# A change to a kernel

A Trainium2 kernel in Tile. Each change is traced through the code before it is run; then its result is given, and at the end why.

## The inputs

From the reference program:

~~~python
D_MODEL = 1024
BATCH = 1
SEQ = 512
DEPTH = 1
GRID_W = 64
CTX_LEN = 256
N_MIXERS = 2
EPS = 1e-6
GLA_HEADS = 4
GLA_KDIM = D_MODEL // 2
GLA_VDIM = D_MODEL
GLA_KHEAD = GLA_KDIM // GLA_HEADS
GLA_VHEAD = GLA_VDIM // GLA_HEADS
GLA_GATE_RANK = 16
GLA_GATE_NORM = 16.0
GLA_CHUNK = 64
POOL_WINDOWS = (2, 4, 8, 16)
POOL_GROUP = D_MODEL // len(POOL_WINDOWS)
N_EXPERTS = 16
N_EXPERT_GROUPS = 4
EXPERTS_PER_GROUP = N_EXPERTS // N_EXPERT_GROUPS
TOP_K = 2
D_EXPERT = D_MODEL // 2
kernel_name = 'hybrid_gla_pool_moe_prefix_dit'
_drawn_inputs = setup_inputs
def setup_inputs(seed: int = 0) -> dict:
    key = jax.random.key(seed)
    ks = jax.random.split(key, 24)
    n_gla = len(range(0, DEPTH, N_MIXERS))
    n_pool = len(range(1, DEPTH, N_MIXERS))
    f32 = jnp.float32
    def nrm(k, shape, fan):
        return jax.random.normal(k, shape, f32) * (fan ** -0.5)
    def rnd(k, shape, s):
        return jax.random.normal(k, shape, f32) * s
    return {
        'x': rnd(ks[0], (BATCH, SEQ, D_MODEL), 1.0),
        'c': rnd(ks[1], (BATCH, D_MODEL), 1.0),
        'ctx': rnd(ks[2], (BATCH, CTX_LEN, D_MODEL), 1.0),
        'c_ctx': rnd(ks[3], (D_MODEL,), 1.0),
        'norm1_g': 1.0 + rnd(ks[4], (DEPTH, D_MODEL), 0.02),
        'norm2_g': 1.0 + rnd(ks[5], (DEPTH, D_MODEL), 0.02),
        'w_mod': 0.5 * nrm(ks[6], (DEPTH, D_MODEL, 6 * D_MODEL), D_MODEL),
        'b_mod': rnd(ks[7], (DEPTH, 6 * D_MODEL), 0.02),
        'gla_w_in': nrm(ks[8], (n_gla, D_MODEL, 2 * GLA_KDIM + 2 * GLA_VDIM), D_MODEL),
        'gla_w_gate_a': nrm(ks[9], (n_gla, 2, D_MODEL, GLA_GATE_RANK), D_MODEL),
        'gla_w_gate_b': nrm(ks[10], (n_gla, 2, GLA_GATE_RANK, GLA_KDIM), GLA_GATE_RANK),
        'gla_b_gate': rnd(ks[11], (n_gla, 2, GLA_KDIM), 0.1),
        'gla_norm_g': 1.0 + rnd(ks[12], (n_gla, GLA_VHEAD), 0.02),
        'gla_w_out': nrm(ks[13], (n_gla, GLA_VDIM, D_MODEL), GLA_VDIM),
        'pool_w': nrm(ks[14], (n_pool, len(POOL_WINDOWS), POOL_GROUP, POOL_GROUP), POOL_GROUP),
        'pool_b': rnd(ks[15], (n_pool, len(POOL_WINDOWS), POOL_GROUP), 0.02),
        'pool_scale': 1.0 + rnd(ks[16], (n_pool, D_MODEL), 0.1),
        'w_router': nrm(ks[17], (D_MODEL, N_EXPERTS), D_MODEL),
        'b_router': rnd(ks[18], (N_EXPERTS,), 0.01),
        'w_gate_e': nrm(ks[19], (DEPTH, N_EXPERTS, D_MODEL, D_EXPERT), D_MODEL),
        'w_up_e': nrm(ks[20], (DEPTH, N_EXPERTS, D_MODEL, D_EXPERT), D_MODEL),
        'w_down_e': nrm(ks[21], (DEPTH, N_EXPERTS, D_EXPERT, D_MODEL), D_EXPERT),
        'final_g': 1.0 + rnd(ks[22], (D_MODEL,), 0.02),
    }
def setup_inputs(seed=0):
    import zlib
    import numpy as np
    out = dict(_drawn_inputs(seed))
    spreads = {}
    factors = {'c_ctx': 2.894,
     'norm1_g': 3.648,
     'gla_b_gate': 3.54,
     'gla_norm_g': 18.005,
     'final_g': 7.833,
     'norm2_g': 8.0,
     'b_router': 6.634}
    for name, (base, spread) in spreads.items():
        noise = np.random.default_rng([zlib.crc32(name.encode()), seed]).standard_normal(out[name].shape)
        drawn = base * np.exp(spread * noise) if base else spread * noise
        out[name] = jnp.asarray(drawn.astype(out[name].dtype))
    for name, factor in factors.items():
        out[name] = (out[name] * factor).astype(out[name].dtype)
    return out
~~~

## The kernel

This version passes the check below. Parts that the changes do not touch are left out, as marked.

~~~python
from contextlib import ExitStack
import concourse.bass as bass
import concourse.tile as tile
from concourse import mybir
from concourse._compat import with_exitstack
from concourse.masks import make_identity
F32 = mybir.dt.float32
F32R = mybir.dt.float32r
BF16 = mybir.dt.bfloat16
I32 = mybir.dt.int32
U8 = mybir.dt.uint8
AF = mybir.ActivationFunctionType
OP = mybir.AluOpType
AX = mybir.AxisListType
PSUM = bass.MemoryType.PSUM
P = 128
D = 1024
T = 512
TC = 256
NT = T // P
H = 4
EPS = 1e-6
GN = 1.0 / 16.0
QS = 128.0 ** -0.5
NE = 16
DE = 512
@with_exitstack
def dit_kernel(ctx: ExitStack, tc: tile.TileContext, I, out):
    nc = tc.nc
    V, S, G, PE = nc.vector, nc.scalar, nc.gpsimd, nc.tensor
    pool = lambda **k: ctx.enter_context(tc.tile_pool(**k))
# ... lines 32 to 38 left out
    def bank(p=None):
        p = p or pa
        return p.tile([P, 512], F32, tag="bk", name="bk")
    def mm3(o, ah, al, bh, bl, first, last):
        PE.matmul(o, ah, bh, start=first, stop=False)
        PE.matmul(o, ah, bl, start=False, stop=False)
        return PE.matmul(o, al, bh, start=False, stop=last)
    def split(hi, lo, full):
        S.copy(hi, full)
        return V.tensor_sub(lo, full, hi.bitcast(F32))
    S.preload_act_table_set("natural_log_exp_and_others")
    glctx = ExitStack()
    hctx = ExitStack()
    gl = glctx.enter_context(tc.tile_pool(name="gl", bufs=1))
    htc_pool = hctx.enter_context(tc.tile_pool(name="htc", bufs=1, side="right"))
    unit = lambda n, w=2048, dt=F32: gl.tile([P, w], dt, name=n)
    glt = lambda n, shape, dt=F32: gl.tile([P] + shape, dt, name=n)
    QQ, AA, A1 = unit("QQ", 4096), unit("AA", 4096), unit("A1")
    B = [unit("B0", 4096), cst.tile([P, 2048], F32, name="B1")]
    E0, F0 = unit("E0"), unit("F0")
    jk = gl.tile([P, 256], BF16, name="jk")
    KK = unit("KK", 4096)
    A = [KK[:, :2048], A1, QQ[:, :2048]]
# ... lines 62 to 65 left out
    raw = gl.tile([32, P], F32, name="raw")
# ... lines 67 to 69 left out
    ident = cst.tile([P, P], F32, name="ident")
# ... lines 71 to 78 left out
    wk = [stg.tile([P, 4, 512], F32, tag="st", name="st") for _ in range(2)]
    CH = [(0, 1), (1, 1), (2, 2), (4, 2), (6, 2)]
    wmA = []
    def load_mod(ch):
        k0, nk = CH[ch]
        wmA.append([wmb[ch][:, s * 1024:s * 1024 + 1024] if nk == 1 else wmb[(2 * ch - 2 + s) % 6] for s in range(2)])
        for s in range(2):
            wmA[ch][s] = wmA[ch][s].rearrange("p (k n) -> p k n", k=8)
            nc.sync.dma_start(wmA[ch][s], wm[:, :, s * 1024 + k0 * P:s * 1024 + (k0 + nk) * P])
        if ch != 1:
            k0 -= k0 % 2
            nc.sync.dma_start(wk[k0 // 4][:, k0 % 4:k0 % 4 + 2], win[:, k0:k0 + 2, 512:1024])
# ... lines 91 to 95 left out
    S.activation(sg, cc, AF.Exp, scale=-1.0)
# ... lines 97 to 103 left out
    def polish(y, v, t, n):
        for _ in range(n):
            V.tensor_mul(t, y, y)
            V.scalar_tensor_tensor(t, t, -0.5, v, op0=OP.mult, op1=OP.mult)
            V.scalar_tensor_tensor(y, t, 1.5, y, op0=OP.add, op1=OP.mult)
    epsc = cst.tile([P, 1], F32, name="epsc")
    V.memset(epsc, EPS)
    def rsqrt(y, ss, n, inv, tag, bias=EPS, act=True, between=None):
        v, t = (rs.tile([P, n], F32, tag=tag + x, name="rs" + x) for x in "vt")
        V.tensor_scalar(v, ss, inv, bias, op0=OP.mult, op1=OP.add)
        if act:
            l = rs.tile([P, n], F32, tag=tag + "l", name="rsl")
            S.activation(l, ss, AF.Ln, scale=inv, bias=epsc if bias is EPS else bias)
            S.activation(y, l, AF.Exp, scale=-0.5)
            if between:
                between()
            polish(y, v, t, 1)
        else:
            h = rs.tile([P, n], I32, tag=tag + "h", name="rsh")
# ... lines 123 to 128 left out
    fh, fl = (htl.tile([P, 6, T], F32R, name=n) for n in ("fh", "fl"))
    fx = htl.tile([P, 2, 2, T], F32R, name="fx")
    HK = (0, 1, 2, 3, 4, 6)
# ... lines 132 to 138 left out
    ng = cst.tile([P, 2], F32, name="ng")
    V.tensor_scalar(ng, vecs[:, 24:26], 0.5, None, op0=OP.mult)
    sh1, a1 = glt("sh1", [8, 2]), glt("a1", [8, 2])
    hhc, hlc = ([f[:, kt] for kt in range(8)] for f in (htc_pool.tile([P, 8, TC], F32R, name=n) for n in ("hhc", "hlc")))
# ... lines 143 to 146 left out
        for kt in range(8):
# ... lines 148 to 180 left out
    for ch, (k0, nk) in enumerate(CH):
        if ch:
            modulate(ch)
        for kt in range(k0, k0 + nk):
            for v, (hh, hl) in enumerate(((hhl, hll), (hhc, hlc))):
                f = xT[1 - v][:, kt]
                V.tensor_scalar(f, f, a1[:, kt, v:v + 1], sh1[:, kt, v:v + 1], op0=OP.mult, op1=OP.add)
                split(hh[kt], hl[kt], f)
    mrd = dram.tile([8, 512], F32, name="mrd")
    h2d = dram.tile([T, D], F32, name="h2d")
    accd = dram.tile([T + P, D], F32, name="accd")
# ... lines 192 to 195 left out
    def mod2(stage):
        h_, kt = divmod(m2[0], 8)
# ... lines 198 to 203 left out
        st = stage if stage is not None else stg.tile([P, 4, 512], F32, tag="st", name="st")
# ... lines 205 to 210 left out
    def mod2_row(h_):
        pm = bank()
        for c4 in range(4):
            PE.matmul(pm[32 * c4:32 * c4 + 32, :], ones32, m2[1 + h_][:, c4], start=True, stop=True, tile_position=(0, 32 * c4))
        V.tensor_add(mrow, mrow, pm)
        for c4 in range(4):
            G.dma_start(mrd[4 * h_ + c4:4 * h_ + c4 + 1, :], mrow[32 * c4:32 * c4 + 1, :])
    bg = []
    def adv(b):
        while b > 0 and bg:
            c = next(bg[0], None)
            if c is None:
                bg.pop(0)
            else:
                b -= c
    def load_w(src, k0):
        t = stg.tile([P, 4, 512], F32, tag="st", name="st")
        nc.sync.dma_start(t, src[:, k0:k0 + 4])
        return t
    cvs = [[cst.tile([P, 2, 512], F32R, name=n + str(k)) for n in ("wh", "wl")] for k in range(2)]
    cv2 = [gl.tile([P, 2, 512], F32R, name=n + "2") for n in ("wh", "wl")]
# ... lines 232 to 234 left out
    def conv(st):
        w = cvs.pop(0)
        cvs.append(w)
        if halves[0]:
            for k in range(2):
                S.copy(w[0][:, k], st[:, k])
                mark[0] = V.tensor_sub(w[1][:, k], st[:, k], w[0][:, k].bitcast(F32))
        else:
            mark[0] = split(w[0], w[1], st)
        return w
    def proj(col, lat_w, ctx_t, lat_t, sts=None, budget=0.0, mods=()):
        nl = 4 if (lat_w or lat_t) else 0
        ps = [bank() for _ in range(nl + (2 if ctx_t else 0))]
        for u in range(2):
            st = sts[u] if sts else load_w(win[:, :, col:col + 512], 4 * u)
            for k2 in range(2):
                wh, wl = conv(st[:, 2 * k2:2 * k2 + 2])
                for k in range(2):
                    kt = 4 * u + 2 * k2 + k
                    for n in range(nl):
                        if lat_w:
                            mm3(ps[n], wh[:, k, n * P:(n + 1) * P], wl[:, k, n * P:(n + 1) * P],
                                hhl[kt], hll[kt], kt == 0, kt == 7)
                        else:
                            mm3(ps[n], hhl[kt][:, n * P:(n + 1) * P], hll[kt][:, n * P:(n + 1) * P],
                                wh[:, k], wl[:, k], kt == 0, kt == 7)
                    for n in range(2 if ctx_t else 0):
                        mm3(ps[nl + n], hhc[kt][:, n * P:(n + 1) * P], hlc[kt][:, n * P:(n + 1) * P],
                            wh[:, k], wl[:, k], kt == 0, kt == 7)
                adv(budget)
# ... lines 265 to 270 left out
    KV, QV = (a.rearrange("p (h s t) -> p h s t", h=4, s=2) for a in (KK, QQ))
    KF, KB, QB, QF = KV[:, :, 0], KV[:, :, 1], QV[:, :, 0], QV[:, :, 1]
# ... lines 273 to 303 left out
    lz = [gl.tile([P, 768], F32R, name="lz0"), cv2[1].rearrange("p k n -> p (k n)")[:, 0:768]]
# ... lines 305 to 313 left out
    AV = AA.rearrange("p (z h t) -> p z h t", z=2, h=4)
    gtmp = E0.rearrange("p (s n) -> p s n", s=4)
    slot = [0]
    def gate(ps, dst, sh):
        tmp = gtmp[:, slot[0] % 4]
        slot[0] += 1
        if sh is not None:
            tmp = tmp.rearrange("p (a n) -> p a n", a=sh)
        S.activation(tmp, ps, AF.Abs)
        S.activation(tmp, tmp, AF.Exp, scale=-1.0)
        S.activation(tmp, tmp, AF.Ln, bias=1.0)
        V.scalar_tensor_tensor(dst, ps, 0.0, tmp, op0=OP.min, op1=OP.subtract)
# ... lines 326 to 343 left out
    def scans():
        for h in range(H):
            V.tensor_tensor_scan(GFc[:, h], smask, GFc[:, h], 0.0, op0=OP.mult, op1=OP.add)
            V.tensor_tensor_scan(GBc[:, h, 0:256], GBc[:, h, 0:256], smask, 0.0, op0=OP.add, op1=OP.mult)
            yield 0.7
# ... lines 349 to 356 left out
    def ctx_keys():
        V.tensor_scalar(tot16, GFc[:, :, 255], GN, None, op0=OP.mult)
        for h in range(H):
            S.activation(ec[:, 0, h], GFc[:, h], AF.Exp, scale=-GN, bias=tot16[:, h:h + 1])
        S.activation(ec[:, 1], GBc[:, :, 0:TC], AF.Exp, scale=GN)
        for z in range(2):
            for n in range(2):
                pt = bank(pb)
                for h in range(H):
                    PE.transpose(pt[:, h * P:(h + 1) * P], ec[:, z, h, n * P:(n + 1) * P], ident)
                V.tensor_mul(kcd[:, z, n], pt, kc[:, n])
                yield 0.6
# ... lines 369 to 380 left out
    def lvl_ps(Kt, Qt, off, w):
        ps = bank(pb)
        pv = ps[:, 0:8 * w].rearrange("p (a c i) -> p a c i", a=2, c=4)
        for a in range(2):
            for c in range(4):
                for q4 in range(4):
                    j0 = c * P + 32 * q4
                    i0 = c * P + (off(q4))
                    PE.matmul(pv[32 * q4:32 * q4 + 32, a, c], Kt(q4, a, j0), Qt(q4, a, i0),
                              start=True, stop=True, tile_position=(0, 32 * q4))
        return pv
    def both(v, h, t0, m):
        a = v[:, h, 0, t0:t0 + 32]
        return bass.AP(tensor=a.tensor, offset=a.offset, ap=[list(a.ap[0]), [2 * m, 16 // m], [512 + m, 2], [1, m]])
    EL = [E0, A1]
# ... lines 396 to 453 left out
    def row0():
        mod2_row(0)
        yield 0.5
# ... lines 457 to 469 left out
    srg = srp.tile([P, 4, 1024], F32, name="srg")
    half = lambda t, k: t[:, k * 1024:(k + 1) * 1024].rearrange("p (h e) -> p h e", h=4)
    SF = [half(A1, 0), half(AA, 0), half(AA, 2), half(F0, 0)]
    SB = [half(F0, 1), half(AA, 3), half(AA, 1), half(A1, 1)]
# ... lines 474 to 511 left out
    adv(1e9)
    tc.keep_in_program_order(S.preload_act_table_set("natural_log_exp_and_others"))
    wo = I["gla_w_out"][0].rearrange("(k p) n -> p k n", p=P)
    wou = [load_w(wo[:, :, 0:512], 4 * u) for u in range(2)]
    wou.append(B[1].rearrange("p (k n) -> p k n", k=4))
    nc.sync.dma_start(wou[2], wo[:, 0:4, 512:1024])
    for c in range(4):
        og = srg[:, c]
        ss = rs.tile([P, 4], F32, tag="oss", name="oss")
        rr = rs.tile([P, 4], F32, tag="orr", name="orr")
# ... lines 522 to 552 left out
    NO = 3
    su = [sm.tile([P, 2048], F32, name="su%d" % k) for k in range(9)]
    R = lambda n, shape, dt=F32: rt.tile([P] + shape, dt, name=n)
    NX, NY = 3, 2
    g1b = R("g1b", [D])
    xgb = [mo.tile([P, D], F32, tag="xg", name="xg", bufs=NX) for _ in range(NX)]
# ... lines 559 to 562 left out
    raw2 = rt.tile([24, P], F32, name="raw2")
# ... lines 564 to 569 left out
    n2b = mo.tile([P, D], F32, tag="t4", name="n2b", bufs=NY)
# ... lines 571 to 589 left out
    for kt in range(8):
# ... lines 591 to 595 left out
    PART = {"a": (0, 1), "b": (2, 3), "d": (4, 5)}
    wts = [{} for _ in range(NE)]
    def load_unit(u, e, s, hs=None):
        t = u[s] if s in u else free.pop(0)
        if t is None:
            t = stg.tile([P, 2048], F32, tag="st", name="st")
# ... lines 602 to 605 left out
        w = w[0, e] if isinstance(e, int) else w[0, bass.ds(e, 1)].rearrange("a k n -> (a k) n")
        h = range(kk) if hs is None else hs
        d = nc.sync.dma_start(t.rearrange("p (k n) -> p k n", k=kk)[:, h.start:h.stop],
                              w.rearrange("(k p) n -> p k n", p=P)[:, kk * v + h.start:kk * v + h.stop])
        if len(dmas) >= 3 and not isinstance(e, int):
            back = 2 if hs is not None or len(dmas) >= 88 else 3
            tc.add_manual_dep(d.ins, dmas[-back].ins.name, mybir.DependencyInfo(mybir.DependencyClass.Sync, mybir.DependencyReason.DATA), reason="queue depth")
        dmas.append(d)
        u[s] = t
    def load_part(u, e, part):
        for s in PART[part]:
            load_unit(u, e, s)
    def release(u, *us):
        free.extend(u.pop(s) for s in us)
        pump()
# ... lines 621 to 624 left out
    plg = pb.tile([P, 4, P], F32, tag="bk", name="plg")
    def oproj(ps, n, w, k, kt):
        mm3(ps, hhl[kt][:, n * P:(n + 1) * P], hll[kt][:, n * P:(n + 1) * P], w[0][:, k], w[1][:, k], kt == 0, kt == 7)
    def x1part(ps, n, hf, eng):
        sl = slice(hf * 512, hf * 512 + 512)
        xr = xrb[n]
        nc.sync.dma_start(xr, I["x"][0, n * P:(n + 1) * P, sl])
        V.tensor_mul(x1[:, n, sl], ps, g1b[:, sl])
        eng.tensor_add(x1[:, n, sl], x1[:, n, sl], xr)
        S.activation(mo.tile([P, 512], BF16, tag="ohx", name="jk2", bufs=NO), x1[:, n, sl], AF.Square, accum_out=ss2[:, n, hf:hf + 1])
    def turn(n, hf, eng=None):
        pt = bank().rearrange("p (k t) -> p k t", k=4)
        for k in range(4):
            kt = 4 * hf + k
            PE.transpose(pt[:, k], x1[:, n, kt * P:(kt + 1) * P], ident)
        x1T[n] = mo.tile([P, DE], F32, tag="he", name="he", bufs=3).rearrange("p (k t) -> p k t", k=4)
        (V.tensor_copy if eng is V else S.copy)(x1T[n], pt)
    def logits(n, hf):
        for k in range(4):
            o, own = (plg3[32 * k:32 * k + 32], True) if n == 3 else (plg[32 * k:32 * k + 32, n], False)
            PE.matmul(o, wra[:, 4 * hf + k], x1T[n][:, k], start=own and hf == 0, stop=n > 1 and hf == 1, tile_position=(0, 32 * k))
# ... lines 646 to 649 left out
    wou.append(load_w(wo[:, :, 512:1024], 4))
    load_part(wts[0], 0, "a")
    load_part(wts[0], 0, "b")
    for k2 in range(4):
        w = first[k2] if k2 < 2 else wconv(2 * k2)
        if k2 == 3:
            with tc.issue_after(mark[0].ins):
                V.scalar_tensor_tensor(a2b, a2b, 1.0, n2b, op0=OP.add, op1=OP.mult)
        for k in range(2):
            for n in range(4):
                oproj(ps[n], n, w, k, 2 * k2 + k)
    load_part(wts[1], 1, "a")
    for n in range(4):
        x1part(ps[n], n, 0, G)
    ps = [bank() for _ in range(4)]
    V.tensor_scalar(ss2[:, :, 2:3], ss2[:, :, 0:1], 1.0 / D, EPS, op0=OP.mult, op1=OP.add)
    w = [wconv(8), wconv(10)]
    load_part(wts[0], 0, "d")
    cvs.append([fx[:, 0], fx[:, 1]])
    ea = [wts[0][x].rearrange("p (k n) -> p k n", k=4)[:, 2 * k2:2 * k2 + 2] for k2 in range(2) for x in PART["a"]]
    for g in range(4):
        for n in range(4):
# ... lines 672 to 680 left out
    NS = 2
    ND = NE - NS
    CAPS = [128] * NS + [192, 160, 128, 128, 112, 88, 80, 64, 64, 64, 64, 64, 32, 32]
# ... lines 684 to 726 left out
    NTL = len(tiles)
# ... lines 728 to 731 left out
    def ln_exp(n):
        V.tensor_scalar(rsv[:, n:n + 1], ss2[:, n, 1:2], 1.0 / D, ss2[:, n, 2:3], op0=OP.mult, op1=OP.add)
        S.activation(rstd2[:, n:n + 1], ss2[:, n, 1:2], AF.Ln, scale=1.0 / D, bias=ss2[:, n, 2:3])
        S.activation(rstd2[:, n:n + 1], rstd2[:, n:n + 1], AF.Exp, scale=-0.5)
    def refine(n):
        y, v, t = rstd2[:, n:n + 1], rsv[:, n:n + 1], lss
        V.tensor_scalar(t, y, y, v, op0=OP.mult, op1=OP.mult)
        V.tensor_scalar(t, t, -0.5, 1.5, op0=OP.mult, op1=OP.add)
        V.tensor_mul(y, y, t)
    def scaled(n, eng, *hs):
        if h2[n] is None:
            h2[n] = mo.tile([P, D], F32, tag="t4", name="h2", bufs=NY) if n < 3 else xgb[0]
        for h in hs:
            sl = slice(h * 512, h * 512 + 512)
            eng.tensor_mul(h2[n][:, sl], x1[:, n, sl], a2b[:, sl])
    def normed(n):
        V.scalar_tensor_tensor(h2[n], h2[n], rstd2[:, n:n + 1], sh2b, op0=OP.mult, op1=OP.add)
        nc.sync.dma_start(h2d[n * P:(n + 1) * P, :], h2[n])
    def second(n):
        x1part(ps[n], n, 1, V)
        nc.sync.dma_start(accd[n * P:(n + 1) * P, :], x1[:, n])
    def project(n, *ks):
        for kt in ks or range(4, 8):
            oproj(ps[n], n, w[kt // 2], kt % 2, kt)
    def score(n):
        PE.matmul(pf[n // 3][:, n], lgT[:, n * P:(n + 1) * P], sel16, start=True, stop=True)
    def add_bias(n):
        V.scalar_tensor_tensor(lg[:, n], pf[n // 3][:, n], rstd2[:, n:n + 1], lb, op0=OP.mult, op1=OP.add)
# ... lines 760 to 791 left out
    lgT = mo.tile([P, DE], F32, tag="he", name="he", bufs=3)
# ... lines 793 to 809 left out
    def warm(n):
        pw = bank(pb)
        for k in range(n):
            PE.matmul(pw, hhl[0][:, 0:P], hhl[0], start=k == 0, stop=k == n - 1)
# ... lines 814 to 836 left out
    V.tensor_reduce(gm, gr, axis=AX.X, op=OP.max)
    V.tensor_tensor(gr, gr, gm.unsqueeze(2).to_broadcast([P, 4, 4]), op=OP.is_equal)
    grb = gr.rearrange("p t g -> p (t g)").unsqueeze(2).to_broadcast([P, 16, 4])
    ohs = R("ohs", [4, NE], BF16)
    V.scalar_tensor_tensor(ohs.rearrange("p t (g e) -> p (t g) e", g=4), rk16, 1.5, grb, op0=OP.is_lt, op1=OP.mult)
    pp = bank(pb)[:, 0:5 * NE].rearrange("p (t e) -> p t e", t=5)
    PE.matmul(pp[:, 0:4], tri, ohs, start=True, stop=False)
    for t in range(3):
        PE.matmul(pp[:, t + 1:4], ones, ohs[:, t].unsqueeze(1).to_broadcast([P, 3 - t, NE]), start=False, stop=t == 2)
    for t in range(4):
        PE.matmul(pp[:, 4], ones, ohs[:, t], start=t == 0, stop=t == 3)
    zm = R("zm", [4, NE])
    cnt = R("cnt", [NE])
    V.scalar_tensor_tensor(zm, pp[:, 0:4], 1.0, ohs, op0=OP.add, op1=OP.mult)
    warm(2)
    hot = mo.tile([P, DE], F32, tag="he", name="hot", bufs=3).rearrange("p (t s) -> p t s", t=4)
    big1 = mo.tile([P, D], F32, tag="t4", name="big1", bufs=NY)
    for t in range(4):
        hotl = V.tensor_scalar(hot[:, t], iot[:, 0:P], zm[:, t, 0:1], rstd2[:, t:t + 1], op0=OP.is_equal, op1=OP.mult)
    def collect(k4):
        pt = bank().rearrange("p (k t) -> p k t", k=4)
        full = mo.tile([P, DE], F32, tag="he", name="full", bufs=3).rearrange("p (k t) -> p k t", k=4)
        for k in range(4):
            kt = 4 * k4 + k
            for t in range(4):
                m = PE.matmul(pt[:, k], x1[:, t, kt * P:(kt + 1) * P], hot[:, t], start=t == 0, stop=t == 3)
        for k in range(4):
            kt = 4 * k4 + k
            S.activation(full[:, k], pt[:, k], AF.Identity, scale=m2T[:, 8 + kt:9 + kt], bias=m2T[:, kt:kt + 1])
        return full, m
    collected = [collect(k4) for k4 in range(2)]
    ctx2.close()
    load_part(wts[1], 1, "b")
    load_part(wts[1], 1, "d")
    V.tensor_copy(cnt, pp[:, 4])
    gix, gix2, gsl = R("gix", [NTL], I32), R("gix2", [NTL], I32), R("gsl", [NTL])
    pis, ixf = R("pis", [NTL, 7]), R("ixf", [NTL])
    def index_of(c0, tiles, pos, vals, wide=False, two=False):
        n = len(tiles)
        cs = slice(c0, c0 + n)
        pi = bank()[:, 0:9 * n].rearrange("p (e v) -> p e v", v=9)
        pj = bank()[:, 0:9 * n].rearrange("p (e v) -> p e v", v=9) if two else pi
        hs = []
        for j, (e, o, w) in enumerate(tiles):
            h = mo.tile([P, 4, P], BF16, tag="ohx", name="ohx", bufs=NO)
            hs.append(h)
            it = iot[:, o:o + P] if w > 64 else (iot2 if w > 32 else iot4)[:, o // P]
            if two or wide:
                V.tensor_tensor(h, it.unsqueeze(1).to_broadcast([P, 4, P]), pos(e).unsqueeze(2).to_broadcast([P, 4, P]), op=OP.is_equal)
            else:
                for t in range(4):
                    V.tensor_scalar(h[:, t], it, pos(e)[:, t:t + 1], None, op0=OP.is_equal)
            m = 2 if two else 9
            for t in range(4):
                PE.matmul(pi[:, j, 0:m], h[:, t], vals(e)[:, t, 0:m], start=t == 0, stop=t == 3)
        x = ixf[:, cs]
        V.scalar_tensor_tensor(x, pi[:, :, 1], pid[:, 1:2], pid[:, 0:1].to_broadcast([P, n]), op0=OP.mult, op1=OP.add)
        def gates_of():
            q = pis[:, cs]
            V.tensor_copy(q, pj[:, :, 2:9])
            g = lambda s: q[:, :, s]
            for s in (0, 3):
                V.tensor_add(g(s), g(s), g(s + 1))
                V.tensor_add(g(s), g(s), g(s + 2))
            V.tensor_sub(g(3), g(3), g(0))
            V.tensor_mul(g(3), g(3), g(6))
            return V.tensor_add(gsl[:, cs], g(3), g(0))
        def second_part():
            for j, (e, _, _) in enumerate(tiles):
                for t in range(4):
                    PE.matmul(pj[:, j, 2:9], hs[j][:, t], vals(e)[:, t, 2:9], start=t == 0, stop=t == 3)
            return gates_of()
        if two:
            return V.tensor_add(gix[:, cs], pi[:, :, 0], x), second_part
        V.tensor_add(x, pi[:, :, 0], x)
        V.tensor_copy(gix[:, cs], x)
        quad = [int(w <= 32) for _, _, w in tiles]
        j0 = 0
        for j in range(1, n + 1):
            if j == n or quad[j] != quad[j0]:
                a = quad[j0]
                V.tensor_scalar(gix2[:, c0 + j0:c0 + j], ixf[:, c0 + j0:c0 + j], 2.0 + 2 * a, top[:, a:a + 1], op0=OP.mult, op1=OP.add)
                j0 = j
        return gates_of()
    vals = lambda e: rv[:, :, e]
    with tc.issue_after(collected[1][1].ins):
        last, rest = index_of(0, tiles[0:NS], lambda e: zm[:, :, e], vals, two=True)
    ctx2 = ExitStack()
    ctx2.enter_context(tc.issue_after(hotl.ins))
    cd = cnt[:, NS:NE]
    b3 = lambda a: a[:, 0:ND * ND].rearrange("p (a b) -> p a b", a=ND)
    rke, eidf, eid = R("rke", [NE]), R("eidf", [ND]), R("eid", [ND], I32)
    V.memset(rke[:, 0:NS], 0.0)
    f_, e_ = cd.unsqueeze(1).to_broadcast([P, ND, ND]), cd.unsqueeze(2).to_broadcast([P, ND, ND])
    V.tensor_tensor(b3(big2), f_, e_, op=OP.is_equal)
    V.tensor_tensor(b3(big1), f_, e_, op=OP.is_gt)
    V.tensor_mul(b3(big2), b3(big2), tlt[:, NS:NE, NS:NE])
    V.tensor_add(b3(big1), b3(big1), b3(big2))
    V.tensor_reduce(rke[:, NS:NE], b3(big1), axis=AX.X, op=OP.add)
    perm = R("perm", [ND, ND])
    V.tensor_tensor(perm, iof[:, 0:ND].unsqueeze(2).to_broadcast([P, ND, ND]),
                    rke[:, NS:NE].unsqueeze(1).to_broadcast([P, ND, ND]), op=OP.is_equal)
    V.tensor_mul(b3(big2), perm, iof[:, NS:NE].unsqueeze(1).to_broadcast([P, ND, ND]))
    V.tensor_reduce(eidf, b3(big2), axis=AX.X, op=OP.add)
    last = eidl = V.tensor_copy(eid, eidf)
    ctx2.close()
    for n in (2, 3):
        with tc.issue_after(eidl.ins):
            scaled(n, V, 0, 1)
            normed(n)
    zk, zp = R("zk", [4, ND]), R("zp", [4, ND])
    with tc.issue_after(last.ins):
        oh = R("oh", [2, 4, NE])
        for k in range(2):
            V.scalar_tensor_tensor(oh[:, k].rearrange("p t (g e) -> p (t g) e", g=4), rk16, float(k), grb, op0=OP.is_equal, op1=OP.mult)
    with tc.issue_after(last.ins):
        last = V.scalar_tensor_tensor(zk, oh[:, 1, :, NS:NE], 1024.0, zm[:, :, NS:NE], op0=OP.mult, op1=OP.add)
    def ranked():
        zz = big1[:, 0:4 * ND * ND].rearrange("p (t a b) -> p t a b", t=4, a=ND)
        V.tensor_mul(zz, zk.unsqueeze(2).to_broadcast([P, 4, ND, ND]), perm.unsqueeze(1).to_broadcast([P, 4, ND, ND]))
        V.tensor_reduce(zk, zz, axis=AX.X, op=OP.add)
        V.tensor_scalar(rv[:, :, NS:NE, 8], zk, 1000.0, None, op0=OP.is_gt)
        V.scalar_tensor_tensor(zp, rv[:, :, NS:NE, 8], -1024.0, zk, op0=OP.mult, op1=OP.add)
    def weights():
        wsel, wsum, gate = big2[:, 256:384].rearrange("p (k t e) -> p k t e", k=2, t=4), R("wsum", [4]), R("gate", [2, 4])
        G.tensor_mul(wsel, oh, sc.unsqueeze(1).to_broadcast([P, 2, 4, NE]))
        for n in (8, 4, 2, 1):
            G.tensor_add(wsel[:, :, :, 0:n], wsel[:, :, :, 0:n], wsel[:, :, :, n:2 * n])
        wk = wsel[:, :, :, 0]
        G.tensor_add(wsum, wk[:, 0], wk[:, 1])
        with tc.issue_after(last.ins):
            V.reciprocal(wsum, wsum)
        G.tensor_mul(gate, wk, wsum.unsqueeze(1).to_broadcast([P, 2, 4]))
        gsp = R("gsp", [2, 3, 4], BF16)
        for s in range(3):
            G.tensor_copy(gsp[:, :, s], gate)
            if s < 2:
                G.tensor_sub(gate, gate, gsp[:, :, s])
        S.copy(rv[:, :, :, 2:8], gsp.rearrange("p k s t -> p t (k s)").unsqueeze(2).to_broadcast([P, 4, NE, 6]))
        S.copy(rv[:, :, 0:NS, 8], oh[:, 1, :, 0:NS])
    halves[0] = False
    g2b = g1b
    nc.scalar.dma_start(g2b, rowb(3))
    fh, fl = (f.rearrange("p k t -> p (k t)") for f in (fh, fl))
    slots = [1, 0, 1]
    parts = lambda d, A: d.rearrange("r (a n) -> (r a) n", a=A)
    def gather(xg, src, idx, n):
        G.indirect_dma_start(out=xg, out_offset=None, in_=src, in_offset=bass.IndirectOffsetOnAxis(ap=idx, axis=0),
                             bounds_check=n - 1, oob_is_err=False)
    def scatter_add(dst, idx, y, n, err=True):
        G.indirect_dma_start(out=dst, out_offset=bass.IndirectOffsetOnAxis(ap=idx, axis=0), in_=y, in_offset=None,
                             bounds_check=n - 1, oob_is_err=err, compute_op=OP.add)
    def xbuf():
        slots[2] += 1
        return xgb[(slots[2] - 1) % NX]
    def areas():
        k = slots[0]
        slots[0] += 1
        return [f[:, (k % 2) * 1024:(k % 2) * 1024 + 1024] for f in (fh, fl)]
    def heareas():
        k = slots[1]
        slots[1] += 1
        return [f[:, 2048 + (k % 2) * 512:2560 + (k % 2) * 512] for f in (fh, fl)]
    class Tile_:
        def __init__(s, c, w):
            s.w = w
            s.idx, s.gs = gix[0:w, c:c + 1], gsl[0:w, c:c + 1]
            s.xg = xbuf()[0:w]
            gather(s.xg, h2d[:, :], s.idx, T)
        def xT(s):
            s.xh, s.xl = [f.rearrange("p (k t) -> p k t", k=8)[:, :, 0:s.w] for f in areas()]
            for k4 in range(2):
                pt = bank().rearrange("p (k t) -> p k t", k=4)
                for k in range(4):
                    kt = 4 * k4 + k
                    PE.transpose(pt[:, k, 0:s.w], s.xg[:, kt * P:(kt + 1) * P], ident[0:s.w, 0:s.w])
                sl = slice(4 * k4, 4 * k4 + 4)
                s.mark0 = split(s.xh[:, sl], s.xl[:, sl], pt[:, :, 0:s.w])
            s.pg, s.pu = bank()[0:s.w], bank()[0:s.w]
        def gu(s, kt, k, gw, uw):
            for o, (wh, wl) in ((s.pg, gw), (s.pu, uw)):
                s.last = mm3(o, s.xh[:, kt], s.xl[:, kt], wh[:, k], wl[:, k], kt == 0, kt == 7)
        def act(s):
            s.he = mo.tile([P, DE], F32, tag="he", name="he", bufs=3)[0:s.w]
            S.activation(s.he, s.pg, AF.Silu)
            V.tensor_mul(s.he, s.he, s.pu)
        def tr(s):
            s.hh, s.hl = [f.rearrange("p (k t) -> p k t", k=4)[:, :, 0:s.w] for f in heareas()]
            pt = bank(pb).rearrange("p (k t) -> p k t", k=4)[:, :, 0:s.w]
            for k in range(4):
                PE.transpose(pt[:, k], s.he[:, k * P:(k + 1) * P], ident[0:s.w, 0:s.w])
            split(s.hh, s.hl, pt)
            s.py = [bank()[0:s.w], bank()[0:s.w]]
        def dn(s, kt, w):
            for a in range(2):
                mm3(s.py[a], s.hh[:, kt], s.hl[:, kt], w[0][:, a], w[1][:, a], kt == 0, kt == 3)
        def store(s):
            s.y = y = mo.tile([P, D], F32, tag="t4", name="y", bufs=NY)[0:s.w]
            for a in range(2):
                sl = slice(a * 512, a * 512 + 512)
                s.mark = V.scalar_tensor_tensor(y[:, sl], s.py[a], s.gs, g2b[0:s.w, sl], op0=OP.mult, op1=OP.mult)
        def scatter(s):
            scatter_add(accd[:, :], s.idx, s.y, T + P)
    class First(Tile_):
        def __init__(s, c, w):
            s.w = w
            s.idx, s.gs = gix[0:w, c:c + 1], gsl[0:w, c:c + 1]
        def xT(s):
            s.pg, s.pu = bank(), bank()
        def gu(s, kt, k, gw, uw):
            for o, w in ((s.pg, gw), (s.pu, uw)):
                PE.matmul(o, collected[kt // 4][0][:, kt % 4], w[:, k], start=kt == 0, stop=kt == 7)
    class Part:
        def __init__(s, c, w):
            s.idx, s.gs, s.late, s.mark = gix2[:, c:c + 1], gsl[:, c:c + 1], None, None
            s.w, s.A = w, P // w
            s.n, s.nk = D // s.A, 8 // s.A
            s.xg = xbuf()
            gather(s.xg[:, 0:s.n], parts(h2d, s.A), s.idx, s.A * T)
        def xT(s):
            pt = bank()
            for k in range(s.nk):
                PE.transpose(pt[:, k * P:(k + 1) * P], s.xg[:, k * P:(k + 1) * P], ident)
            xr = s.xg[:, 512:512 + s.n]
            V.tensor_copy(xr, pt[:, 0:s.n])
            s.xr = xr.rearrange("p (k a t) -> p k a t", k=s.nk, a=s.A)
            s.p = bank()[:, 0:s.n]
        def groups(s, o, l, r, first, last):
            for a in range(s.A):
                PE.matmul(o[s.w * a:s.w * a + s.w], l, r(a), start=first, stop=last, tile_position=(0, s.w * a))
        def gu(s, kt, k, gw, uw):
            c = lambda a: a * s.n % 512
            s.groups(s.p, s.xr[:, kt % s.nk, kt // s.nk], lambda a: (gw, uw)[2 * a // s.A][:, k, c(a):c(a) + s.n], kt == 0, kt == 7)
        def act(s):
            s.he = mo.tile([P, DE], F32, tag="he", name="he", bufs=3)
            S.copy(s.he[:, 0:s.n], s.p)
        def tr(s):
            pt = bank(pb)
            for k in range(s.nk):
                PE.transpose(pt[:, k * P:(k + 1) * P], s.he[:, k * P:(k + 1) * P], ident)
            pt = pt[:, 0:s.n].rearrange("p (k a t) -> p k a t", k=s.nk, a=s.A)
            s.hr = s.he[:, 0:s.n // 2].rearrange("p (k a t) -> p k a t", k=s.nk, a=s.A // 2)
            S.activation(s.hr, pt[:, :, 0:s.A // 2], AF.Silu)
            V.tensor_mul(s.hr, s.hr, pt[:, :, s.A // 2:s.A])
            s.py = bank()[:, 0:s.n]
        def dn(s, kt, w):
            s.groups(s.py, s.hr[:, kt % s.nk, kt // s.nk], lambda a: w[:, a * s.n:a * s.n + s.n], kt == 0, kt == 3)
        def store(s):
            if s.late is not None:
                V.scalar_tensor_tensor(s.late, s.py, s.gs, fin["g2"][:, 0:s.n], op0=OP.mult, op1=OP.mult)
                s.y = s.late
                return
            s.y = y = mo.tile([P, D], F32, tag="t4", name="y", bufs=NY)[:, 0:s.n]
            for a in range(s.A):
                q = slice(s.w * a, s.w * a + s.w)
                s.mark = V.scalar_tensor_tensor(y[q], s.py[q], s.gs[q], g2b[q, a * s.n:a * s.n + s.n], op0=OP.mult, op1=OP.mult)
        def scatter(s):
            scatter_add(parts(accd, s.A), s.idx, s.y, s.A * (T + P), False)
    class Expert:
        def __init__(s, tls, first=False):
            s.raw, s.turned = all(w <= 64 for _, w in tls), False
            s.tls = [(First if first else Tile_ if w > 64 else Part)(c, w) for c, w in tls]
        def up(s, u, part):
            if part == "a":
                for t in s.tls:
                    t.xT()
            g_, u_ = [u[x].rearrange("p (k n) -> p k n", k=4) for x in PART[part]]
            raw = s.raw or isinstance(s.tls[0], First)
            for k2 in range(2):
                if not raw:
                    with ExitStack() as cc:
                        if s is ex[1] and part == "a":
                            for i in [scored[0], eidl]:
                                cc.enter_context(tc.issue_after(i.ins))
                        gw, uw = [conv(f[:, 2 * k2:2 * k2 + 2]) for f in (g_, u_)]
                for k in range(2):
                    for t in s.tls:
                        w = (2 * k2 + k, g_, u_) if raw or isinstance(t, Part) else (k, gw, uw)
                        t.gu(4 * (part == "b") + 2 * k2 + k, *w)
            if part == "b":
                for t in s.tls:
                    t.act()
            release(u, *PART[part])
        def turn(s):
            if not s.turned:
                for t in s.tls:
                    t.tr()
            s.turned = True
        def down(s, u):
            s.turn()
            for kt in range(4):
                w = u[4 + kt // 2][:, kt % 2 * D:kt % 2 * D + D]
                if not s.raw:
                    ws = conv(w.rearrange("p (a n) -> p a n", a=2))
                for t in s.tls:
                    t.dn(kt, w if isinstance(t, Part) else ws)
                if kt % 2:
                    release(u, 4 + kt // 2)
            for t in s.tls:
                t.store()
            s.mark = s.tls[-1].mark
        def scatter(s):
            for t in s.tls:
                t.scatter()
    queue = []
    for i in range(2, NE):
        for j, part in [(i, "a"), (i, "b")] if i in (2, NE - 1) else [(i, "a"), (i - 1, "d"), (i, "b")] + [(i, "d")] * (i == NE - 2):
            queue += [(j, s) for s in PART[part]]
    regs = {}
    def pump():
        while queue and free:
            i, s = queue.pop(0)
            if i not in regs:
                p_ = order[i] - NS
                regs[i] = nc.values_load(eid[0:1, p_:p_ + 1], engines=[nc.sync.engine], min_val=0, max_val=NE - 1)
            load_unit(wts[i], regs[i], s)
    def index_for(g):
        c0 = cols[order[g[0]]][0][0]
        c1 = cols[order[g[-1]]][-1][0] + 1
        index_of(c0, tiles[c0:c1], lambda e: zp[:, :, e - NS], vals, wide=g[0] == 2)
    one = raw2[0:1, :]
    ss3, rstd3 = R("ss3", [4]), R("rstd3", [4])
    fin = {}
    def finish_consts():
        f, e = free.pop(0), free.pop(0)
        fin["g"], fin["j"], fin["row"] = f[:, 0:1024], f[:, 1024:2048], f[0:1, 1024:2048]
        fin["y"], fin["z"] = [[u[:, h * 1024:h * 1024 + 1024] for u in (free.pop(0), free.pop(0)) for h in range(2)] for _ in range(2)]
        fin["h"], fin["g2"], fin["y15"] = [e[:, k * 512:k * 512 + 512] for k in range(3)]
        nc.scalar.dma_start(fin["row"], I["final_g"].rearrange("(o n) -> o n", o=1))
        V.memset(one, 1.0)
        lay("g2", g2b)
    def lay(name, src):
        A = P // tiles[-1][2]
        for a in range(A):
            q, n = slice(P // A * a, P // A * (a + 1)), D // A
            S.copy(fin[name][q, 0:n], src[q, a * n:a * n + n])
    def finish_g():
        for a in range(2):
            sl = slice(a * 512, a * 512 + 512)
            pt = bank()
            PE.matmul(pt, one, fin["row"][:, sl], start=True, stop=True)
            S.copy(fin["g"][:, sl], pt)
        lay("h", fin["g"])
    def finish_load(ts=range(4)):
        for t in ts:
            nc.sync.dma_start(fin["y"][t], accd[t * P:(t + 1) * P, :])
    def squares(t):
        S.activation(fin["j"], fin["y"][t], AF.Square, accum_out=ss3[:, t:t + 1])
    def finish_rsqrt(t):
        rsqrt(rstd3[:, t:t + 2], ss3[:, t:t + 2], 2, 1.0 / D, "a", between=(lambda: finish_mul(3)) if t else None)
    def finish_mul(t):
        (V if t % 2 else G).tensor_mul(fin["z"][t], fin["y"][t], fin["g"])
    def finish(t):
        z, r = fin["z"][t], rstd3[:, t:t + 1]
        V.tensor_scalar(z, z, r, None, op0=OP.mult)
        nc.sync.dma_start(out[0, t * P:(t + 1) * P, :], z)
    def finish_half(t):
        squares(t)
        finish_mul(t)
        if t == 0:
            finish_mul(1)
        squares(t + 1)
        finish_rsqrt(t)
        finish(t)
        finish(t + 1)
    QA = P // tiles[-1][2]
    SELP = wr.rearrange("p k e -> p (k e)")
    sv = SELP.rearrange("p (a b) -> p a b", a=QA)
    for a in range(QA):
        ia = ident[:, a * P // QA:(a + 1) * P // QA].unsqueeze(1).to_broadcast([P, QA, P // QA])
        V.tensor_add(sv, sv, ia) if a else V.tensor_copy(sv, ia)
    lrs = R("lrs", [1])
    def late_rows(t):
        t.z = xbuf()[:, 0:t.n]
        gather(t.z, parts(accd, t.A), t.idx, t.A * T)
    def late_add(t):
        V.tensor_add(t.z, t.z, t.y)
    def late_square(t):
        S.activation(mo.tile([P, 512], BF16, tag="ohx", name="jk3", bufs=NO)[:, 0:t.n], t.z, AF.Square, accum_out=lss)
    def late_out(t):
        pt = bank(pb)
        PE.matmul(pt[:, 0:1], SELP, lss, start=True, stop=True)
        rsqrt(lrs, pt[:, 0:1], 1, 1.0 / D, "x")
        V.scalar_tensor_tensor(t.z, t.z, lrs, fin["h"][:, 0:t.n], op0=OP.mult, op1=OP.mult)
    def late_store(t):
        G.indirect_dma_start(out=parts(out[0], t.A), out_offset=bass.IndirectOffsetOnAxis(ap=t.idx, axis=0), in_=t.z, in_offset=None,
                             bounds_check=t.A * T - 1, oob_is_err=False)
    with tc.manual_schedule(engines={G.engine}):
        ex = [Expert(cols[order[0]], True)]
        ex.append(Expert(cols[order[1]]))
        weights()
        ranked()
        for i in range(NE - 1):
            ex[i].up(wts[i], "a")
            if i == 1:
                with tc.issue_after(ex[1].tls[0].last.ins):
                    rest()
                    index_for(range(2, 4))
            while i and len(ex) < min(NE, i + 3):
                ex.append(Expert(cols[order[len(ex)]]))
            if i:
                ex[i - 1].down(wts[i - 1])
            ex[i].up(wts[i], "b")
            if i % 2 and i + 3 < NE:
                index_for(range(i + 3, min(i + 5, NE)))
            if i:
                ex[i - 1].scatter()
    finish_consts()
    tail = {G.engine, V.engine, S.engine, PE.engine, nc.sync.engine}
    with tc.manual_schedule(engines=tail):
        p_, q_ = ex[NE - 2:]
        p, q = p_.tls[0], q_.tls[0]
        p.late = mo.tile([P, D], F32, tag="t4", name="y", bufs=NY)[:, 0:p.n]
        q.late = fin["y15"][:, 0:q.n]
        p_.down(wts[NE - 2])
        p_.scatter()
        G.drain()
        finish_g()
        q_.up(wts[NE - 1], "a")
        q_.up(wts[NE - 1], "b")
        for c in "uFab":
            if c == "F":
                finish_load()
            elif c in "0123":
                finish_load([int(c)])
            else:
                load_unit(wts[NE - 1], regs[NE - 1], {"u": 4}.get(c, 5), {"a": range(1), "b": range(1, 2)}.get(c))
        late_rows(q)
        q_.turn()
        S.preload_act_table_set("natural_log_exp_and_others")
        for h in range(2):
            finish_half(2 * h)
        q_.down(wts[NE - 1])
        late_add(q)
        late_square(q)
        late_out(q)
        late_store(q)
    ctx2 = ExitStack()
    ctx2.enter_context(tc.issue_after(ex[10].mark.ins))
    NB = 9
    cap = R("cap", [NE])
    tmp4 = rk16
    step = tmp4.rearrange("p a b -> p (a b)")[:, 0:NE]
    V.memset(cap, float(CAPS[-1]))
    for r in range(ND - 1):
        if CAPS[NS + r] > CAPS[NS + r + 1]:
            V.tensor_scalar(step, rke, r + 0.5, float(CAPS[NS + r] - CAPS[NS + r + 1]), op0=OP.is_lt, op1=OP.mult)
            V.tensor_add(cap, cap, step)
    V.memset(cap[:, 0:NS], 128.0)
    cand, capb = lg, R("capb", [4, NE])
    for b in range(4):
        V.tensor_scalar(capb[:, b], cap, 128.0 * b, None, op0=OP.add)
        V.tensor_tensor(cand[:, b], cnt, capb[:, b], op=OP.is_gt)
    cf = cand.rearrange("p b e -> p (b e)")
    cr = sel.rearrange("p t e -> p (t e)")
    V.tensor_tensor_scan(cr, cf, cf, 0.0, op0=OP.add, op1=OP.bypass)
    nblk = R("nblk", [1], I32)
    V.tensor_scalar(nblk, cr[:, 63:64], float(NB), None, op0=OP.min)
    V.tensor_mul(cr, cr, cf)
    eidb, eidi, off = R("eidb", [NB]), R("eidi", [NB], I32), R("off", [NB])
    ohe = big2[:, 256:256 + NB * NE].rearrange("p (k e) -> p k e", k=NB)
    pmo, k1o = [f.rearrange("p (x t) -> p x t", x=NB) for f in (sc.rearrange("p t e -> p (t e)")[:, 0:4 * NB], big2[:, 512 - 4 * NB:512])]
    t64 = big2[:, 0:64]
    for x in range(NB):
        V.scalar_tensor_tensor(t64, cr, float(x + 1), capb.rearrange("p b e -> p (b e)"), op0=OP.is_equal, op1=OP.mult)
        V.tensor_reduce(off[:, x:x + 1], t64, axis=AX.X, op=OP.add)
        V.tensor_scalar(t64, cr, float(x + 1), None, op0=OP.is_equal)
        V.tensor_reduce(ohe[:, x], t64.rearrange("p (b e) -> p e b", b=4), axis=AX.X, op=OP.add)
        ob = ohe[:, x].unsqueeze(1).to_broadcast([P, 4, NE])
        V.tensor_mul(tmp4.rearrange("p (t e) f -> p t (e f)", t=4), zm, ob)
        V.tensor_reduce(pmo[:, x], tmp4.rearrange("p (t e) f -> p t (e f)", t=4), axis=AX.X, op=OP.add)
        V.tensor_mul(tmp4.rearrange("p (t e) f -> p t (e f)", t=4), oh[:, 1], ob)
        V.tensor_reduce(k1o[:, x], tmp4.rearrange("p (t e) f -> p t (e f)", t=4), axis=AX.X, op=OP.add)
    V.tensor_mul(big2[:, 0:NB * NE].rearrange("p (x e) -> p x e", x=NB), ohe, iof.unsqueeze(1).to_broadcast([P, NB, NE]))
    V.tensor_reduce(eidb, big2[:, 0:NB * NE].rearrange("p (x e) -> p x e", x=NB), axis=AX.X, op=OP.add)
    V.tensor_copy(eidi, eidb)
    V.tensor_sub(pmo, pmo, off.unsqueeze(2).to_broadcast([P, NB, 4]))
    pmx = R("pmx", [4])
    ctx2.close()
    n = nc.values_load(nblk[0:1, 0:1], min_val=0, max_val=NB)
    with tc.For_i(0, n, 1) as x:
        e = nc.values_load(eidi[0:1, bass.ds(x, 1)], engines=[nc.sync.engine], min_val=0, max_val=NE - 1)
        V.tensor_copy(pmx, pmo[:, bass.ds(x, 1), :].rearrange("p a t -> p (a t)"))
        V.tensor_copy(rv[:, :, 0, 8], k1o[:, bass.ds(x, 1), :].rearrange("p a t -> p (a t)"))
        index_of(0, [(0, 0, P)], lambda e_: pmx, lambda e_: rv[:, :, 0])
        q.scatter()
        V.tensor_scalar(gix2[:, NTL - 1:NTL], gix2[:, NTL - 1:NTL], 2 * q.A * T, None, op0=OP.add)
        o, u = Expert([(0, P)]), {}
        keep = list(free)
        for part in "abd":
            load_part(u, e, part)
        o.up(u, "a")
        o.up(u, "b")
        o.down(u)
        o.scatter()
        finish_load()
        finish_half(0)
        finish_half(2)
        free[:] = keep
_INS = ["x", "c", "ctx", "c_ctx", "norm1_g", "norm2_g", "w_mod", "b_mod", "gla_w_in", "gla_w_gate_a",
        "gla_w_gate_b", "gla_b_gate", "gla_norm_g", "gla_w_out", "w_router", "b_router", "w_gate_e",
        "w_up_e", "w_down_e", "final_g"]
def kernel(**inputs):
    import numpy as _np
    import concourse.bacc as _bacc
    from concourse.bass_utils import run_bass_kernel_spmd as _run
    nc = _bacc.Bacc("TRN2", target_bir_lowering=False, num_devices=1)
    arrays, ins = {}, {}
    for name in _INS:
        a = _np.ascontiguousarray(inputs[name])
        arrays[f"in_{name}_dram"] = a
        ins[name] = nc.dram_tensor(f"in_{name}_dram", a.shape, mybir.dt.from_np(a.dtype), kind="ExternalInput").ap()
    out = nc.dram_tensor("out_0_dram", (1, T, D), F32, kind="ExternalOutput").ap()
    with tile.TileContext(nc) as tc:
        dit_kernel(tc, ins, out)
    r = _run(nc, [arrays], core_ids=[0])
    return r.results[0]["out_0_dram"]
~~~

## The check

Each version is built for the chip and then run in the instruction-level simulator with its race detector on. The run must end, and the outputs must be finite and agree with the reference within bounds. A version can fail by a data race, a semaphore race, a deadlock, NaN or inf, wrong values, a read of memory that it has not written, or a refusal by the build. The simulator fills memory that was never written with NaN and refuses most reads of bytes that still belong to an earlier tile. Tile gives a tile its slot at its first write; tiles of one tag take their slots in the order in which the code first writes them, while other ready work may be reordered; a deadlock over slots is found when the kernel is built.

## Change 1, to the kernel above

~~~diff
--- before.py
+++ after.py
@@ -1029,7 +1029,7 @@
             s.py = [bank()[0:s.w], bank()[0:s.w]]
         def dn(s, kt, w):
             for a in range(2):
-                mm3(s.py[a], s.hh[:, kt], s.hl[:, kt], w[0][:, a], w[1][:, a], kt == 0, kt == 3)
+                s.last = mm3(s.py[a], s.hh[:, kt], s.hl[:, kt], w[0][:, a], w[1][:, a], kt == 0, kt == 3)
         def store(s):
             s.y = y = mo.tile([P, D], F32, tag="t4", name="y", bufs=NY)[0:s.w]
             for a in range(2):
@@ -1132,6 +1132,9 @@
                     t.dn(kt, w if isinstance(t, Part) else ws)
                 if kt % 2:
                     release(u, 4 + kt // 2)
+            if s is not ex[0]:
+                s.store()
+        def store(s):
             for t in s.tls:
                 t.store()
             s.mark = s.tls[-1].mark
@@ -1223,18 +1226,22 @@
                              bounds_check=t.A * T - 1, oob_is_err=False)
     with tc.manual_schedule(engines={G.engine}):
         ex = [Expert(cols[order[0]], True)]
+        weights()
         ex.append(Expert(cols[order[1]]))
-        weights()
         ranked()
+        with tc.issue_after(eidl.ins):
+            S.preload_act_table_set("silu_and_others")
         for i in range(NE - 1):
-            ex[i].up(wts[i], "a")
             if i == 1:
-                with tc.issue_after(ex[1].tls[0].last.ins):
+                ex[0].down(wts[0])
+                with tc.issue_after(ex[0].tls[0].last.ins):
                     rest()
                     index_for(range(2, 4))
+                ex[0].store()
+            ex[i].up(wts[i], "a")
             while i and len(ex) < min(NE, i + 3):
                 ex.append(Expert(cols[order[len(ex)]]))
-            if i:
+            if i > 1:
                 ex[i - 1].down(wts[i - 1])
             ex[i].up(wts[i], "b")
             if i % 2 and i + 3 < NE:
~~~

### Trace

1. The hunks in order.
 - `Tile_.dn` now stores the result of `mm3` in `s.last`. No operand changes. `First` inherits it; `Part` has its own `dn`.
 - `Expert.down` ends after the releases and calls `s.store()` only when `s is not ex[0]`. The stores and `s.mark` move into the new `Expert.store`.
 - `weights()` moves ahead of the construction of `ex[1]`, which gathers on GpSimd into `xgb`. It touches `wsel` (in `big2`), `wsum`, `gate`, `gsp` and `rv`.
 - A preload of `silu_and_others` is added under `issue_after(eidl.ins)`.
 - At i == 1 the order becomes `ex[0].down`, `rest()`, `index_for(range(2, 4))`, `ex[0].store`, `ex[1].up("a")`. It touches `cvs`, `heareas`, the `bk` banks, tags `ohx` and `t4`, and the `free` list.
 - The later `down` is guarded by `i > 1`.

2. Is every tile stored exactly once? At i = 0 nothing goes down. At i = 1, `ex[0].down(wts[0])` skips the store and `ex[0].store()` follows. At i = 2, `ex[1].down` stores inside, and so on to i = 14 with `ex[13]`. In the tail, `p_.down` and `q_.down` store inside. In the `For_i`, `o` is not `ex[0]`, so it stores too. `ex[10].mark` is still set by `s.mark = s.tls[-1].mark`. The name `ex` is bound before any `down` runs. No store is doubled or lost.

3. Is `ex[0].tls[0].last` defined before use? `First.gu` sets no `last`, so the value must come from `dn`. `CAPS` begins with 128 for the first two ranks, and `Expert(..., True)` makes a `First`, whose `dn` is `Tile_.dn`. `down` runs kt = 0..3 and a = 0..1, so `last` is the closing matmul of kt = 3, a = 1. It is assigned before the `with` opens.

4. Does `ex[0].down` have its inputs at the new place? `turn` reads `s.he`, written by `act` at the end of `ex[0].up(..., "b")` at i = 0. `wts[0]` units 4 and 5 come from `load_part(wts[0], 0, "d")`, far earlier. `s.raw` is False for width 128, so `ws = conv(...)` is bound. `tr` takes `heareas` k = 0, columns 2048:2560 of `fh` and `fl`, which is slice 4 of the old projection operands. Those are tracked tiles, and the reads by `oproj` precede this write in code order, as they did before. `ex[1].xT` still takes `areas` k = 1, columns 1024:2048, disjoint from it.

5. Can the gate values arrive too late for the store? `store` reads `s.gs`, a column of `gsl`. `gates_of` writes that in `rest()`, after the matmuls into `pj[:, j, 2:9]`. Those read `rv[..., 2:8]` and `rv[:, :, 0:NS, 8]`, both written by ScalarE in `weights()`. The new code order is `weights()`, `rest()`, `ex[0].store()`, so producer precedes consumer throughout.

6. Can the bank order close a cycle? `pj` was named early, but it is first written in `rest()`, so it needs its slot only there. At i = 1 the live banks from pool `pa` are two for `s.py`, then `pj`, then the `pi` of `index_for`: four at most. `ex[0].pg` and `pu` end with `act`. `proj` with `lat_t` and `ctx_t` holds six `bank()` tiles at once from the same default pool, and the out-projection holds four. Formerly `ex[1].pg` and `pu` were open alongside `pj` and `pi`; now they open after the store has freed `s.py`. The `pb` bank of `tr` is freed by `split`.

7. Does the new edge on TensorE form a loop? The matmuls of `rest()` and `index_for` go behind the last down matmul of `ex[0]`. That matmul needs `hh` and `hl`, the converted "d" weights and the `py` banks. `hh` comes from `he`, which needs the two up banks; the converted weights need DMAs already requested. None of these needs `gsl`, `pj` or the later index columns. `ex[0].store` needs `rest()`, but it lies outside the chain to `last`. There is no back edge.

8. Tag `ohx` has `NO = 3`. The two `hs` of `tiles[0:NS]` stay live until `rest()`. Nothing in `ex[0].down` writes this tag. `rest()` is traced before the first new `ohx` of `index_for`, so its reads can free the slots. With three slots, the tiles of `index_for` rotate one by one, each freed by its own matmuls.

9. Tag `t4` has `NY = 2`. `big1` is last read by `ranked()`, before the loop, and `h2[2]` ends with the DMA of `normed(2)`. `ex[0]`'s `y` is first written in its store and lives until `ex[0].scatter()` at the end of i = 1. The next `y` is `ex[1]`'s at i = 2. One slot is held across the gap, so this waits on nothing later.

10. The convert buffers: `cvs` has three pairs after `cvs.append([fx[:, 0], fx[:, 1]])`. `ex[0].down` now makes four conversions before `ex[1].up("a")` makes its pairs. Each down conversion is consumed before the pair recurs. `gw` and `uw` are adjacent in a rotation of three, so they never coincide. The buffers are fixed tiles with tracked reads and writes; only the phase of the rotation changed.

11. The `free` list: releases formerly ran ex0 a, ex0 b, ex1 a, ex0 d, ex1 b, and now run ex0 a, ex0 b, ex0 d, ex1 a, ex1 b. `release` appends and `pump` pops at once. All units have the same 2048 columns, so the loads merely exchange buffers. `ex[0].down` frees 4 and 5 only from data already requested, and `wts[1]` was loaded before any pump traced here. The next load therefore never waits on an expert whose own weights sit behind it. The body of `load_unit` is partly left out; its call order and count are unchanged. From i = 2 on the pattern matches the old one, so `finish_consts` finds six units as before.

12. GpSimd runs in program order here. Could `weights()` ahead of the `ex[1]` gather block it? Its `tensor_mul` needs `oh` and `sc`; the reciprocal on VectorE needs the GpSimd sum and sits behind `last`, the `zk` operation. None of them needs `xgb` or the gather. The gather needs `gix` and `h2d`, written by VectorE and by the DMAs of `normed`. The move is only a delay. `wsel` sits at `big2[:, 256:384]`, while `ranked` uses `big1`; `b3(big2)` ends at column 196. The GpSimd operands stay in SBUF, as before.

13. Does the table preload endanger Ln and Exp? `issue_after` adds an edge only for instructions on the engine of `eidl`, VectorE, so the ScalarE preload may get none and could float ahead of routing activations. The Trainium skill's ScalarE page warns that a function missing from the active set gives wrong output without a fault, and that a compiler pass places a load before every activation that needs one. The base already relies on that placement: it preloads the logarithm set and later runs `AF.Silu` with no preload in between. A floated preload then costs time only. The set name itself is new, and whether the builder knows it cannot be read from the printed lines.

14. A correction to step 12's "only a delay": the gather now also trails the reciprocal chain, but `ex[1].xT`, its reader, has itself moved behind `ex[0].store`. `ex[2]` and `ex[3]` are still gathered after both `index_for` and `ex[1].up("a")`, so the `xgb` rotation and the reads before each overwrite keep their order.

15. Weighing: no step found a missing producer, an over-held slot or a cycle. The riskiest new access is the late store of `ex[0]`, reading `py` and `gsl` after `rest()` and `index_for`. It is closed by `rest()` preceding `ex[0].store()` and by only four live banks. The remaining doubt is the unordered preload with its new set name, and the hidden pool sizes. The forecast is that the version passes.

Verdict before the run: it passes the check (chance of passing: 87 in 100).

### Result

The version passed the check. It also gave the right result on a Trainium2 chip.

## Why change 1 passed

A near version read memory that it had not written, or went out of bounds:

~~~text
RuntimeError: Attempt to read data for sbuf tensor gsl_3328 (id: 177) accessed memory that's potentially conflicting with
  - QQ_82 (line 54, id: 6)
~~~

From that version to this one:

~~~diff
--- before.py
+++ after.py
@@ -1030,5 +1030,5 @@
         def dn(s, kt, w):
             for a in range(2):
-                mm3(s.py[a], s.hh[:, kt], s.hl[:, kt], w[0][:, a], w[1][:, a], kt == 0, kt == 3)
+                s.last = mm3(s.py[a], s.hh[:, kt], s.hl[:, kt], w[0][:, a], w[1][:, a], kt == 0, kt == 3)
         def store(s):
             s.y = y = mo.tile([P, D], F32, tag="t4", name="y", bufs=NY)[0:s.w]
@@ -1133,4 +1133,7 @@
                 if kt % 2:
                     release(u, 4 + kt // 2)
+            if s is not ex[0]:
+                s.store()
+        def store(s):
             for t in s.tls:
                 t.store()
@@ -1224,15 +1227,17 @@
     with tc.manual_schedule(engines={G.engine}):
         ex = [Expert(cols[order[0]], True)]
+        weights()
         ex.append(Expert(cols[order[1]]))
-        weights()
         ranked()
+        with tc.issue_after(eidl.ins):
+            S.preload_act_table_set("silu_and_others")
         for i in range(NE - 1):
             if i == 1:
                 ex[0].down(wts[0])
-            ex[i].up(wts[i], "a")
-            if i == 1:
-                with tc.issue_after(ex[1].tls[0].last.ins):
+                with tc.issue_after(ex[0].tls[0].last.ins):
                     rest()
                     index_for(range(2, 4))
+                ex[0].store()
+            ex[i].up(wts[i], "a")
             while i and len(ex) < min(NE, i + 3):
                 ex.append(Expert(cols[order[len(ex)]]))
~~~

The easiest place to break is the early `ex[0].down(wts[0])` at i = 1. The store that used to follow at once reads `s.gs`, a column of `gsl`, in `V.scalar_tensor_tensor(y[:, sl], s.py[a], s.gs, ...)`. For the first two tiles, `gsl` is written only by `gates_of`, reached through `rest()`.

In the near version `down` still ended with the stores, and `ex[0].down(wts[0])` stood before `rest()`. Nothing had written `gsl` when it was read, so its bytes still belonged to `QQ`. The message names exactly that pair. Tile orders a read behind writes already traced; it cannot make it wait for a write that the code issues later. This rule is seen in the code order and the message together.

The passing version keeps the matmuls early but holds the stores back with `if s is not ex[0]: s.store()`. It then calls `rest()`, `index_for(range(2, 4))` and `ex[0].store()` in that order, so `gsl` has its writer first. Every other expert still stores inside `down`, once each. The index matmuls are anchored on `ex[0].tls[0].last`, which `Tile_.dn` now sets before the `with` opens, and that matmul needs nothing from `rest()`.

The trace in hindsight. The forecast was right. Step 5 decided it: `gsl` is written by `gates_of` in `rest()`, and `rest()` precedes `ex[0].store()`. Step 2 shows that each store happens once, and steps 3 and 7 close the anchor. Recounting gives four live banks, 196 columns of `b3(big2)`, six units popped by `finish_consts` and `ex[13]` at i = 14, all as written. Step 11 leaned on `load_unit`, partly left out, and step 13 left the name `silu_and_others` open; the build and the run settle that the name is accepted and that the unseen pool sizes suffice.

To carry over. When a consumer's matmul phase is moved ahead of the code that produces its scale factors, check the final store separately: list every operand it reads and confirm that each writer is already traced at the new place.
